# A change to a kernel

A Trainium2 kernel in raw Bass. Each change is traced through the code before it is run; then its result is given, and at the end why.

## The inputs

From the reference program:

~~~python
D_MODEL = 1024
BATCH = 1
SEQ = 128
DEPTH = 2
DEC_BATCH = 1
DEC_SEQ = 256
PAST_LEN = 128
GRID_W = 64
HEAD_DIM = 64
N_HEADS_NA = 8
WIN_ROWS = 8
WIN_COLS = 16
N_HEADS_SWA = 4
N_KV_SWA = 2
SWA_RADIUS = 128
SWA_BLOCK = 128
N_HEADS_RET = 4
RET_CHUNK = 128
CTX_Q_BLOCK = 128
WIDTH_NA = N_HEADS_NA * HEAD_DIM
WIDTH_SWA = N_HEADS_SWA * HEAD_DIM
WIDTH_KV_SWA = N_KV_SWA * HEAD_DIM
WIDTH_RET = N_HEADS_RET * HEAD_DIM
IN_SPLITS = (WIDTH_NA, WIDTH_NA, WIDTH_NA, WIDTH_SWA, WIDTH_KV_SWA, WIDTH_KV_SWA,
             WIDTH_RET, WIDTH_RET, WIDTH_RET, WIDTH_RET, D_MODEL, D_MODEL, D_MODEL)
IN_COLS = sum(IN_SPLITS)
N_GROUPS = 4
EXPERTS_PER_GROUP = 4
N_EXPERTS = N_GROUPS * EXPERTS_PER_GROUP
TOP_K_EXPERT = 2
D_EXPERT = D_MODEL // 4
ROPE_BASE = 10000.0
EPS = 1e-6
kernel_name = "hybrid_dit_natten_swa_retention_hmoe_step"
F32 = jnp.float32
~~~

The reference program's inputs, by name, type and shape:

~~~text
x_prompt: float32 [1, 128, 1024]
x_sample: float32 [1, 256, 1024]
c: float32 [1, 1024]
cache_na_k: float32 [1, 2, 8, 128, 64]
cache_na_v: float32 [1, 2, 8, 128, 64]
cache_swa_k: float32 [1, 2, 2, 128, 64]
cache_swa_v: float32 [1, 2, 2, 128, 64]
state_ret: float32 [1, 2, 2, 4, 64, 64]
c_ctx: float32 [1024]
ada_w: float32 [2, 1024, 6144]
ada_b: float32 [2, 6144]
norm1_g: float32 [2, 1024]
norm2_g: float32 [2, 1024]
w_in: float32 [2, 1024, 6144]
na_rpb: float32 [2, 8, 15, 31]
swa_sink: float32 [2, 4]
ret_decay: float32 [2, 2, 4]
ret_norm_g: float32 [2, 256]
w_br_na: float32 [2, 512, 1024]
w_br_swa: float32 [2, 256, 1024]
w_br_ret: float32 [2, 256, 1024]
w_out: float32 [2, 1024, 1024]
router_group_w: float32 [2, 1024, 4]
router_group_b: float32 [2, 4]
router_expert_w: float32 [2, 1024, 16]
router_expert_b: float32 [2, 16]
w_gate: float32 [2, 16, 1024, 256]
w_up: float32 [2, 16, 1024, 256]
w_down: float32 [2, 16, 256, 1024]
final_norm_g: float32 [1024]
~~~

## The kernel

This version passes the check below. Parts that the changes do not touch are left out, as marked.

~~~python
from contextlib import ExitStack
import numpy as np
import concourse.bass as bass
from concourse import mybir
F32 = mybir.dt.float32
F32R = mybir.dt.float32r
U32 = mybir.dt.uint32
I32 = mybir.dt.int32
ALU = mybir.AluOpType
ACT = mybir.ActivationFunctionType
AX_X = mybir.AxisListType.X
P = 128
D = 1024
DEPTH = 2
TILES = 3
TOK = TILES * P
KT = D // P
GRID_W = 64
HD = 64
HEADS_NA, HEADS_SWA, KV_SWA, HEADS_RET = 8, 4, 2, 4
WIN_COLS, WIN_ROWS = 16, 8
RPB_W = 2 * WIN_COLS - 1
RPB = (2 * WIN_ROWS - 1) * RPB_W
GRID_ROWS = 256 // GRID_W
N_EXP, N_GRP, D_EXP = 16, 4, 256
IN_COLS = 6144
EPS = 1e-6
NEG = -1e30
EXTRA = 5
BLOCKS = N_EXP + EXTRA
QA, KA, VA, QS, KS, VS, QR, KR, VR, GR = 0, 512, 1024, 1536, 1792, 1920, 2048, 2304, 2560, 2816
Z_COLS = 3072
CH = 256
SLOTS = 4
Z_CHUNKS = Z_COLS // CH
G_CHUNKS = (IN_COLS - Z_COLS) // CH
LAYER_CHUNKS = 6 * 4 + Z_CHUNKS + G_CHUNKS + 4 + 4 + 2 * N_EXP + N_EXP
SLOT_LOADS = 16 * LAYER_CHUNKS // SLOTS
BIAS_W = P + 6 * GRID_W
C_IDENT, C_COS, C_SIN = 0, 128, 192
C_COLMASK = 256
C_SWAMASK = 320
C_POS = 1088
C_IOTA = 1092
C_TURN = 1108
C_BEFORE = 1236
C_ONE = 1364
C_BLOCK = 1365
C_GROUP = 1381
C_LANE = 1383
C_TOKEN = 1511
C_BLOCKS = 1514
C_END = 1536
C_MASKF, C_MASKB, C_DIFFF, C_DIFFB = 1536, 1664, 1792, 1920
C_ALL = 2048
# ... lines 56 to 94 left out
def build(nc, a, out):
    ctx = ExitStack()
    with ctx:
        def sb(name, shape, dtype=F32):
            return ctx.enter_context(nc.sbuf_tensor(name, shape, dtype))
        def sem(name):
            return ctx.enter_context(nc.semaphore(name))
# ... lines 102 to 109 left out
        def gate_tile(f):
            at = 9216 + f * TOK
            if f >= 16:
                at = (1 + (f - 16) % 4 // 2) * Z_COLS + (KA if f < 20 else KR) + (f % 2) * TOK
            return arena[:, at:at + TOK]
# ... lines 115 to 132 left out
        lane = arena[:, 12432:12438].rearrange("p (k t) -> p k t", k=2)
        first = arena[:, 12438:12444].rearrange("p (k t) -> p k t", k=2)
        at_lane = arena[:, 12448:13216].rearrange("p (k t n) -> p k t n", k=2, t=TILES)
        at_block = arena[:, 13216:13348].rearrange("p (k t n) -> p k t n", k=2, t=TILES)
# ... lines 137 to 200 left out
        slot_i = ctx.enter_context(nc.sbuf_tensor("slot_i", [P, 2, TILES], U32))
        token_i = ctx.enter_context(nc.sbuf_tensor("token_i", [P, 22], U32))
        extra_i = ctx.enter_context(nc.sbuf_tensor("extra_i", [1, 8], I32))
        fing = biasT[:, 0:D]
        ps = ctx.enter_context(nc.psum_tensor("ps", [P, 8, 512], F32))
        ident = cst[:, C_IDENT:C_IDENT + P]
        init_loaded = sem("init_loaded")
        INIT_LOADS = 5
        x_loaded = sem("x_loaded")
        SMALL_L = 16 * 27
# ... lines 211 to 217 left out
        ADA = 12
# ... lines 219 to 226 left out
        POOL_L = 3
# ... lines 228 to 231 left out
        hT_act = sem("hT_act")
        split_hi, split_lo = sem("split_hi"), sem("split_lo")
        whi_ready, wlo_ready = sem("whi_ready"), sem("wlo_ready")
        QUARTERS = 4 * (Z_CHUNKS + G_CHUNKS + 4)
        quarter_done = sem("quarter_done")
        QD = 3 * (Z_CHUNKS + G_CHUNKS + 4)
# ... lines 238 to 240 left out
        KV_L = 5 * 16
        rot_act = sem("rot_act")
        rot_dve = sem("rot_dve")
        RD = 6
# ... lines 245 to 249 left out
        BIAS_L = 2 + HEADS_NA
# ... lines 251 to 275 left out
        GT = 24
# ... lines 277 to 314 left out
        DVE_CHAIN = 138
# ... lines 316 to 319 left out
        GROUPS = [(t, kind) for t in range(TILES) for kind in range(3)]
        SCALED = (0, 1, 2, 3, 8, 9, 13, 14)
        POSITION = [0, 2, 1, 3]
        SEG = {}
# ... lines 324 to 328 left out
        BR_EXTRA = 32
        SLOT_LAYER = SLOT_LOADS + BR_EXTRA
        def moe_seq(u):
            return 0 if u < 0 else 2 + 3 * u
        def moe_down_seq(u):
            return 3 * (u + 1) + 4
        def blocks(l, i, u):
            return l * N_EXP + i * 4 + (u + 1)
        passed = sem("passed")
        def wait_apart(eng, semaphore, value):
            eng.wait_ge(semaphore, value)
            eng.sem_inc(passed, 1)
        SPLIT = {"z": 0, "g": Z_CHUNKS, "out": Z_CHUNKS + G_CHUNKS}
        def hi_quarter(eng, l, seg, i, u, q):
            n = SPLIT[seg] + u + 1
            slot = (u + 1) % SLOTS
            if q == 0:
                eng.wait_ge(slot_loaded[slot], l * SLOT_LAYER + i * 16 + 16 * (SEG[seg] // SLOTS + (u + 1) // SLOTS + 1)
                            + (BR_EXTRA if seg == "out" else 0))
            if q == 1:
                eng.wait_ge(chunk_done, l * LAYER_CHUNKS + i * SLOTS + (SEG[seg] + SLOTS + u + 1))
            else:
                eng.wait_ge(quarter_done, l * QD + i * 12 + (3 * n + max(q - 1, 0) + 1))
            eng.activation(w_hi[:, q % 2], ring[:, slot, 2 * q:2 * q + 2, :], ACT.Copy).then_inc(whi_ready, 1)
        def lo_quarter(eng, l, seg, i, u, q):
            n = SPLIT[seg] + u + 1
            eng.wait_ge(whi_ready, l * QUARTERS + i * 16 + (4 * n + q + 1))
            eng.tensor_tensor(w_lo[:, q % 2], ring[:, (u + 1) % SLOTS, 2 * q:2 * q + 2, :], w_hi[:, q % 2].bitcast(F32),
                              ALU.subtract).then_inc(wlo_ready, 1)
        def split_segment(quarter, eng, l, seg, after, first=0):
            for q in range(first, 4):
                quarter(eng, l, seg, 0, -1, q)
            with eng.Fori(0, G_CHUNKS // SLOTS - 1) as i:
                for u in range(4):
                    for q in range(4):
                        quarter(eng, l, seg, i, u, q)
                        if q == 1:
                            after(i, u - 1)
            for u in range(3):
                for q in range(4):
                    quarter(eng, l, seg, G_CHUNKS // SLOTS - 1, u, q)
                    if q == 1:
                        after(G_CHUNKS // SLOTS - 1, u - 1)
            after(G_CHUNKS // SLOTS - 1, 2)
        INTER = {1: (3, 0), 2: (4, 1)}
        block = ctx.enter_context(nc.Block())
        @block.sync
        def _(sp):
# ... lines 377 to 384 left out
            def put(slot, src, l, seq):
                sp.wait_ge(chunk_done, l * LAYER_CHUNKS + (seq + 1))
                sp.dma_start(ring[:, slot] if src.shape[1] == KT else
                             ring[:, slot].rearrange("p k c -> p (k c)").rearrange("p (j n) -> p j n", n=D),
                             src).then_inc(slot_loaded[slot], 16)
            with sp.Fori(0, DEPTH) as l:
                seq = [0]
                def columns(w, first, count, rows="(p k) c -> p k c"):
                    base = seq[0]
                    with sp.Fori(0, count // SLOTS) as i:
                        for s in range(SLOTS):
                            col = sp.snap(i * (SLOTS * CH) + (first + s * CH))
                            kw = {"k": KT} if rows.startswith("(p k)") else {"p": P}
                            src = w[bass.ds(l, 1)].rearrange("a r c -> (a r) c").rearrange(rows, **kw)[:, :, bass.ds(col, CH)]
                            put(s, src, l, i * SLOTS + (base + s))
                    seq[0] += count
# ... lines 401 to 414 left out
                def expert(name, e, slot, i, n):
                    w = a[name].rearrange("l e r c -> (l e) r c")[bass.ds(e, 1)]
                    w = w.rearrange("a (p j) c -> p (a j) c", j=2) if name == "w_down" else \
                        w.rearrange("a (p k) c -> p (a k) c", k=KT)
                    put(slot, w, l, i * 12 + (SEG["moe"] + n))
# ... lines 420 to 422 left out
                def step(i, u):
                    n = moe_seq(u)
                    e = sp.snap(l * N_EXP + i * 4 + (u + 1))
                    expert("w_gate", e, n % SLOTS, i, n)
                    expert("w_up", e, (n + 1) % SLOTS, i, n + 1)
                    before = sp.snap(l * N_EXP + i * 4 + u)
                    expert("w_down", before, (n + 2) % SLOTS, i, n + 2)
# ... lines 430 to 438 left out
                with sp.If(extra > 0):
                    wait_apart(sp, chunk_done, l * LAYER_CHUNKS + (LAYER_CHUNKS + SLOTS))
                    for n in range(EXTRA):
                        owner_of = sp.value_load(extra_i[0:1, n + 1:n + 2], min_val=0, max_val=N_EXP - 1)
                        e = sp.snap(l * N_EXP + owner_of)
                        if n:
                            wait_apart(sp, ov_y, l * EXTRA + n)
                        for slot, name in enumerate(("w_gate", "w_up", "w_down")):
                            w = a[name].rearrange("l e r c -> (l e) r c")[bass.ds(e, 1)]
                            if name == "w_down":
                                sp.dma_start(ring[:, slot].rearrange("p k c -> p (k c)").rearrange("p (j n) -> p j n", n=D),
                                             w.rearrange("a (p j) c -> p (a j) c", j=2)).then_inc(ov_w, 16)
                            else:
                                sp.dma_start(ring[:, slot], w.rearrange("a (p k) c -> p (a k) c", k=KT)).then_inc(ov_w, 16)
                    wait_apart(sp, ov_y, l * EXTRA + EXTRA)
                with sp.Else():
                    sp.sem_inc(ov_w, 16 * 3 * EXTRA)
                assert seq[0] == LAYER_CHUNKS
        @block.tensor
        def _(pe):
            def loaded(seg, l, i, s, more=0):
                first = 16 * (SEG[seg] // SLOTS + 1 + more) + (BR_EXTRA if SEG[seg] >= SEG["br"] else 0)
                pe.wait_ge(slot_loaded[s], l * SLOT_LAYER + i * 16 + first)
            def columns_of_mod(l, section, which):
                pe.wait_ge(ada_row, l * ADA + 2 * section + 4 + 1)
                for sec in range(2):
                    for k in range(KT):
                        mm = pe.matmul(ps[:, 7, (sec * KT + k) * 2:(sec * KT + k) * 2 + 2],
                                       mrow[:, sec * D + k:(sec + 1) * D:KT], cst[:, C_GROUP:C_GROUP + 2],
                                       start=True, stop=True)
                mm.then_inc(mod_psum, 1)
            def broadcast_gate(l, section):
                pe.wait_ge(ada_row, l * ADA + 2 * section + 2 + 1)
                for cnd in range(2):
                    for half in range(2):
                        pe.matmul(ps[:, 4 + 2 * cnd + half, :], cst[:, C_GROUP + cnd:C_GROUP + cnd + 1].to_broadcast([P, P]),
                                  mrow[:, half * 512:(half + 1) * 512], start=True, stop=True).then_inc(gb_psum, 1)
            def norm_transposes(l, section, which):
                pe.wait_ge(xn_ready, l * XN + 3 * which + 3)
                pe.wait_ge(ada_row, l * ADA + 2 * section + 4 + 1)
                for k in range(KT):
                    if k == KT - 1:
                        columns_of_mod(l, section, which)
                        pe.wait_ge(mod_ready, l * MODR + 2 * which + 2)
                    for t in range(TILES):
                        mm = pe.transpose(ps[:, k, t * P:(t + 1) * P], xn[:, t, k:D:KT], ident)
                    mm.then_inc(xT_psum, 1)
                pe.wait_ge(hT_dve, l * HT + 8 * which + 8)
                wait_apart(pe, hT_act, l * HT + 8 * which + 8)
            pe.wait_ge(init_loaded, 16 * INIT_LOADS)
            pe.wait_ge(init_dve, 3)
            with pe.Fori(0, DEPTH) as l:
                def ada_rows(seg, count, b0=0):
                    for i in range(count):
                        for s in range(SLOTS):
                            loaded(seg, l, i, s)
                            for k in range(KT):
                                g = 32 * (k % 4)
                                mm = pe.matmul(ps[g:g + 32, b0 + 2 * i + s // 2, (s % 2) * CH:(s % 2 + 1) * CH], cond32[:, k, :],
                                               ring[:, s, k, :], start=(k < 4), stop=(k >= 4), tile_position=(0, g))
                            mm.then_inc(chunk_done, 1)
                ada_rows("ada0", 2)
                norm_transposes(l, 0, 0)
                wait_apart(pe, split_lo, l * 4 + 4)
                with pe.Fori(0, Z_CHUNKS // SLOTS) as i:
                    for s in range(SLOTS):
                        b = 3 * (s % 2)
                        if s % 2 == 0:
                            pe.wait_ge(zt_dve, l * ZD + i * 2 + s // 2 + 1)
                        else:
                            pe.wait_ge(zt_act, l * ZD + i * 2 + s // 2 + 1)
                        for q in range(4):
                            pe.wait_ge(wlo_ready, l * QUARTERS + i * 16 + (4 * s + q + 1))
                            for t in range(TILES):
                                for k in range(2 * q, 2 * q + 2):
                                    for n, (hx, wx) in enumerate(((h_hi, w_hi), (h_hi, w_lo), (h_lo, w_hi))):
                                        mm = pe.matmul(ps[:, b + t, 0:CH], hx[:, k, t * P:(t + 1) * P], wx[:, q % 2, k % 2, :],
                                                       start=(k == 0 and n == 0), stop=(k == KT - 1 and n == 2))
                            mm.then_inc(quarter_done if q < 3 else chunk_done, 1)
                pe.wait_ge(zt_dve, l * ZD + ZD + 1)
                pe.wait_ge(zt_act, l * ZD + ZD + 1)
                pe.wait_ge(small_loaded, l * SMALL_L + SMALL_L)
                for h in range(HEADS_NA):
                    pe.matmul(ps[:, h, 0:384], cst[:, C_TURN:C_TURN + P], bias_turned[:, h, :],
                              start=True, stop=True).then_inc(bias_psum, 1)
                pe.wait_ge(bias_ready, l * BIAS_L + BIAS_L)
                for u in range(TP):
                    if u == 10:
                        pe.wait_ge(rot_dve, l * RD + RD)
                        pe.wait_ge(rot_act, l * 2 + 2)
                    if u >= 8:
                        pe.wait_ge(*((t_dve, l * TD + ((u - 8) // 2 + 1)) if u % 2 == 0 else
                                     (t_act, l * TA + ((u - 8) // 2 + 1))))
                    b = u % 8
                    if u == 8:
                        for j in range(4):
                            mm = pe.transpose(ps[:, b, j * P:(j + 1) * P],
                                              cache_k[:, 2 * j:2 * j + 2, :].rearrange("p h d -> p (h d)"), ident)
                    elif u == 9:
                        mm = pe.transpose(ps[:, b, 0:P], cache_k[:, 8:10, :].rearrange("p h d -> p (h d)"), ident)
                    else:
                        v = u if u < 8 else u - 2
                        for t in range(TILES):
                            if v < 8:
                                src = zt[:, t, QA + v * P:QA + (v + 1) * P]
                            elif v < 11:
                                src = rot[:, t, (v - 8) * P:(v - 7) * P]
                            else:
                                src = zt[:, t, QR + (v - 11) * P:QR + (v - 10) * P]
                            mm = pe.transpose(ps[:, b, t * P:(t + 1) * P], src, ident)
                    mm.then_inc(t_psum, 1)
                pe.wait_ge(t_dve, l * TD + TD)
                pe.wait_ge(t_act, l * TA + TA)
                def heads_of(g):
                    t, kind = GROUPS[g]
                    for j in range(4):
                        if kind < 2:
                            h = 4 * kind + j
                            hp, qb, kb, cb = HD * (h % 2), h // 2, 4 + h // 2, h // 2
                            v0, vc = VA + h * HD, h
                        else:
                            pos = POSITION[j]
                            hp, qb, kb, cb = HD * (pos % 2), 8 + pos // 2, 10, 4
                            v0, vc = VS + (j // 2) * HD, 8 + j // 2
                        yield t, j, hp, qb, kb, cb, v0, vc
                def scores(g):
                    t, kind = GROUPS[g]
                    heads = list(heads_of(g))
                    order = (0, 2, 1, 3) if kind == 2 else (0, 1, 2, 3)
                    def product(j, keys, at, n):
                        _, _, hp, qb, kb, cb, _, _ = heads[j]
                        k = kcT[hp:hp + HD, cb, :] if keys == "context" else qkT[hp:hp + HD, kb, (0 if t == 0 else P):(P if t == 0 else TOK)]
                        return pe.matmul(ps[:, j, at:at + n], qkT[hp:hp + HD, qb, t * P:(t + 1) * P], k, start=True, stop=True)
                    if g >= 1:
                        pe.wait_ge(s_ready, l * SU + 4 * g)
                    if t == 0:
# ... lines 575 to 583 left out
                def prob_transposes(g, j):
                    t = GROUPS[g][0]
                    u = 4 * g + j
                    pe.wait_ge(exp_ready, l * SU + (u + 1))
                    if u >= 2:
                        pe.wait_ge(pT_ready, l * SU + (u - 1))
                    for c in range(1 if t == 0 else 3):
                        mm = pe.transpose(ps[:, 4 + u % 2, c * P:(c + 1) * P], sbuf_s[:, g % 2, j, c * P:(c + 1) * P], ident)
                    mm.then_inc(pt_psum, 1)
# ... lines 593 to 671 left out
                for j in range(KT):
                    s = j // 2
                    b = 3 * (j % 2)
                    if j % 2 == 0:
                        first = 16 * (SEG["br"] // SLOTS) + 48
                        pe.wait_ge(slot_loaded[s], l * SLOT_LAYER + first)
                    if j == 0:
                        pe.wait_ge(gb_ready, l * GB + 4)
# ... lines 680 to 734 left out
                def inputs_turned(i, u):
                    buf = (u + 1) % 4
                    pe.wait_ge(xg_loaded[buf], l * 64 + i * 16 + 16 * ((u + 1) // 4 + 1))
                    if u >= 0:
                        pe.wait_ge(hg_act, blocks(l, i, u))
                        pe.wait_ge(hg_dve, blocks(l, i, u))
                    for k in range(KT):
                        mm = pe.transpose(ps[:, k // 4, (k % 4) * P:(k % 4 + 1) * P], xg[:, buf, k * P:(k + 1) * P], ident)
                    mm.then_inc(xgT_psum, 1)
# ... lines 744 to 756 left out
                def activations_turned(i, u):
                    pe.wait_ge(a_made, blocks(l, i, u) + 2)
                    for j in range(2):
                        mm = pe.transpose(ps[:, 4, j * P:(j + 1) * P], act_a[:, (u + 1) % 2, j:CH:2], ident)
                    mm.then_inc(aT_psum, 1)
                def down(i, u, last=False):
                    pe.wait_ge(aTs_ready, blocks(l, i, u) + 1)
                    pe.wait_ge(y_act, blocks(l, i, u) + 1)
                    pe.wait_ge(y_dve, blocks(l, i, u) + 1)
                    n = 11 if last else moe_down_seq(u)
                    loaded("moe", l, i * 3, n % SLOTS, n // SLOTS)
                    w = ring[:, n % SLOTS].rearrange("p k c -> p (k c)").rearrange("p (j n) -> p j n", n=D)
                    for half in range(2):
                        for j in range(2):
                            mm = pe.matmul(ps[:, 5 + half, :], aTs[:, (u + 1) % 2, j, :], w[:, j, half * 512:(half + 1) * 512],
                                           start=(j == 0), stop=(j == 1))
                        mm.then_inc(y_psum if half == 0 else chunk_done, 1)
# ... lines 774 to 825 left out
        def _(dve):
            count = [0]
            def link(ins):
                count[0] += 1
                ins.then_inc(dve_chain, 1)
            def linked(l):
                dve.wait_ge(dve_chain, l * DVE_CHAIN + count[0])
            def bcast(ap, shape, axis):
                return ap.unsqueeze(axis).to_broadcast(shape)
            dve.wait_ge(init_loaded, 16 * INIT_LOADS)
            dve.memset(mhalf[:, :], -0.5)
            dve.memset(zero1[:, :], 0.0)
            dve.memset(cond32[:, :, 2:32], 0.0)
            dve.scalar_tensor_tensor(out=lgt[:, 1, :], in0=lgt[:, 0, :], scalar=-1.0, in1=lgt[:, 0, :],
                                     op0=ALU.mult, op1=ALU.max).then_inc(init_dve, 1)
            dve.wait_ge(act_init, 1)
            dve.scalar_tensor_tensor(out=cond[:, :, :].rearrange("p k c -> p c k"), in0=condt[:, :, :], scalar=1.0, in1=condr[:, :, :],
                                     op0=ALU.add, op1=ALU.mult).then_inc(init_dve, 1)
            dve.wait_ge(init_dve, 2)
            dve.tensor_scalar(cond32[:, :, 0:2], cond[:, :, :], 0.5, None, ALU.mult).then_inc(init_dve, 1)
            dve.wait_ge(act_init, 3)
            dve.scalar_tensor_tensor(out=lg[:, :], in0=lgt[:, 0, :], scalar=0.0, in1=lgt[:, 3, :],
                                     op0=ALU.min, op1=ALU.subtract).then_inc(init_dve, 1)
            dve.wait_ge(init_dve, 4)
            lgv = lg[:, :].rearrange("p (l r h) -> p l r h", l=DEPTH, r=2)
            for d in range(2):
                dve.tensor_scalar(qdec[:, :, d, :], lgv[:, :, d, :], cst[:, C_POS + d:C_POS + d + 1], None,
                                  ALU.mult).then_inc(init_dve, 1)
                dve.tensor_scalar(kdec[:, :, d, :], lgv[:, :, d, :], cst[:, C_POS + 2 + d:C_POS + 3 + d], None,
                                  ALU.mult).then_inc(init_dve, 1)
                rows = slice(d * HD, (d + 1) * HD)
                dve.tensor_scalar(cdl[rows, :, :, :], lgv[rows, :, :, d:4:2], float(P), None,
                                  ALU.mult).then_inc(init_dve, 1)
            dve.wait_ge(act_init, 22)
            dve.tensor_scalar(kdec[:, :, :, :], kdec[:, :, :, :], HD ** -0.5, None, ALU.mult).then_inc(init_dve, 1)
            decv = dec[:, :, :, :].rearrange("p l h q -> p (l h) q")
            back = work[:, 0:1024].rearrange("p (n q) -> p n q", q=P)
            dve.tensor_tensor(decv, decv, bcast(once[:, 0:128], [P, 8, P], 1), ALU.mult).then_inc(init_dve, 1)
            dve.tensor_tensor(back, back, bcast(once[:, 128:256], [P, 8, P], 1), ALU.mult).then_inc(init_dve, 1)
            dve.wait_ge(init_dve, 13)
            dve.tensor_tensor(decv, decv, back, ALU.add).then_inc(init_dve, 1)
            dve.wait_ge(init_dve, 14)
            with dve.Fori(0, DEPTH) as l:
                def done(seg, n):
                    dve.wait_ge(chunk_done, l * LAYER_CHUNKS + (SEG[seg] + SLOTS) + n)
                def ada_rows(seg, count, b0=0):
                    for n in range(2 * count):
                        done(seg, 2 * (n + 1))
                        dve.tensor_copy(mrow[:, n * 512:(n + 1) * 512], ps[:, b0 + n, :]).then_inc(ada_row, 1)
                def gate_rows(which):
                    dve.wait_ge(adab_loaded, l * 64 + 32 * (which + 1))
                    for n in range(4):
                        dve.wait_ge(gb_psum, l * GB + 4 * which + n + 1 + 1)
                        row = gb[:, n // 2, (n % 2) * 512:(n % 2 + 1) * 512]
                        dve.tensor_tensor(row, row, ps[:, 4 + n, :], ALU.add).then_inc(gb_ready, 1)
                def modulation_columns(which):
                    dve.wait_ge(mod_psum, l * MODP + which + 1)
                    dve.wait_ge(gains_loaded, l * 64 + 64)
                    v = ps[:, 7, 0:32].rearrange("p (s k c) -> p s k c", s=2, c=2)
                    link(dve.tensor_tensor(scale[:, :, :], v[:, 1], bcast(modb[:, 2 * which + 1, :], [P, KT, 2], 2), ALU.add))
                    dve.tensor_tensor(shift[:, :, :], v[:, 0], bcast(modb[:, 2 * which, :], [P, KT, 2], 2),
                                      ALU.add).then_inc(mod_ready, 1)
                    linked(l)
                    dve.scalar_tensor_tensor(out=scale[:, :, :], in0=scale[:, :, :], scalar=1.0,
                                             in1=bcast(gain[:, which, :], [P, KT, 2], 2),
                                             op0=ALU.add, op1=ALU.mult).then_inc(mod_ready, 1)
                def norm(which):
                    dve.wait_ge(rstd_ready, l * RS + which + 1)
                    for t in range(TILES):
                        dve.tensor_scalar(xn[:, t, :], x[:, t, :], rstd[:, t:t + 1], None, ALU.mult).then_inc(xn_ready, 1)
                    ada_rows("ada3" if which else "ada0", 2)
                    modulation_columns(which)
                    dve.wait_ge(mod_ready, l * MODR + 2 * which + 2)
                    for k in range(0, KT, 2):
                        dve.wait_ge(xT_psum, l * XT + 8 * which + k + 1)
                        for c, (n0, n1) in enumerate(((0, P), (P, TOK))):
                            dve.tensor_scalar(hT[:, k, n0:n1], ps[:, k, n0:n1], scale[:, k, c:c + 1], shift[:, k, c:c + 1],
                                              ALU.mult, ALU.add).then_inc(hT_dve, 1)
                norm(0)
                for r in range(4):
                    dve.wait_ge(split_hi, l * 4 + r + 1)
                    dve.tensor_tensor(h_lo[:, 2 * r:2 * r + 2, :], hT[:, 2 * r:2 * r + 2, :],
                                      h_hi[:, 2 * r:2 * r + 2, :].bitcast(F32), ALU.subtract).then_inc(split_lo, 1)
                def even_products(i, u):
                    if (u + 1) % 2 == 0:
                        done("z", i * SLOTS + (u + 2))
                        dve.tensor_copy(zt[:, :, bass.ds(i * (SLOTS * CH) + (u + 1) * CH, CH)],
                                        ps[:, 0:3, 0:CH]).then_inc(zt_dve, 1)
                split_segment(lo_quarter, dve, l, "z", even_products)
                for q in range(2):
                    lo_quarter(dve, l, "g", 0, -1, q)
                for h in range(HEADS_NA):
                    dve.wait_ge(bias_psum, l * HEADS_NA + h + 1)
                    dve.tensor_tensor(biasT[:, h * BIAS_W + P:(h + 1) * BIAS_W].rearrange("p (s c) -> p s c", s=6),
                                      ps[:, h, 0:384].rearrange("p (s c) -> p s c", s=6),
                                      bcast(cst[:, C_COLMASK:C_COLMASK + GRID_W], [P, 6, GRID_W], 1),
                                      ALU.add).then_inc(bias_ready, 1)
                dve.wait_ge(zt_dve, l * ZD + ZD + 1)
                dve.wait_ge(zt_act, l * ZD + ZD + 1)
                for n, (odd, tab) in enumerate(((0, C_COS), (1, C_SIN), (0, C_SIN), (1, C_COS))):
                    src = zt[:, 1:3, QS + odd:QS + 384:2].rearrange("p t (h i) -> p t h i", i=32)
                    tabs = bcast(cst[:, tab:tab + 64].rearrange("p (t i) -> p t i", t=2), [P, 2, 6, 32], 2)
                    link(dve.tensor_tensor(rprod[:, n], src, tabs, ALU.mult))
                linked(l)
                for odd in range(2):
                    op = ALU.add if odd else ALU.subtract
                    for t in range(2):
                        o = rot[:, 1 + t, odd:256:2].rearrange("p (ha hb i) -> p hb ha i", ha=2, hb=2)
                        i0, i1 = (rprod[:, 2 * odd + m, t, 0:4, :].rearrange("p (hb ha) i -> p hb ha i", ha=2) for m in range(2))
                        dve.tensor_tensor(o, i0, i1, op).then_inc(rot_dve, 1)
                    dve.tensor_tensor(rot[:, 1:3, 256 + odd:384:2].rearrange("p t (h i) -> p t h i", i=32),
                                      rprod[:, 2 * odd, :, 4:6, :], rprod[:, 2 * odd + 1, :, 4:6, :], op).then_inc(rot_dve, 1)
                for u in range(0, TP, 2):
                    dve.wait_ge(t_psum, l * TP + u + 1)
                    if u == 8:
                        dve.tensor_copy(kcT[:, 0:4, :].rearrange("p b n -> p (b n)"), ps[:, 0, :]).then_inc(t_dve, 1)
                        continue
                    v = u if u < 8 else u - 2
                    dve.tensor_scalar(qkT[:, v, :], ps[:, u % 8, 0:TOK], HD ** -0.5 if v in SCALED else 1.0, None,
                                      ALU.mult).then_inc(t_dve, 1)
                dve.wait_ge(bias_ready, l * BIAS_L + BIAS_L)
                dve.wait_ge(small_loaded, l * SMALL_L + SMALL_L)
                def maxima(g):
                    t, kind = GROUPS[g]
                    if g >= 2:
                        dve.wait_ge(pt_psum, l * SU + 4 * (g - 1))
                    for j in range(4):
                        wait_apart(dve, s_psum, l * SU + 4 * g + ((0, 2, 3, 3)[j] if kind == 2 else j) + 1)
                        w = P if t == 0 else 384
                        h = 4 * kind + j if kind < 2 else 0
                        if kind == 2 and t:
                            add = cst[:, C_SWAMASK + 384 * (t - 1):C_SWAMASK + 384 * t]
                        else:
                            b0 = h * BIAS_W + (0, 256, 0)[t]
                            add = biasT[:, b0:b0 + w]
                        dve.tensor_tensor_reduce(sbuf_s[:, g % 2, j, 0:w], ps[:, (4 * g + j) % 4, 0:w], add, 1.0, NEG,
                                                 ALU.add, ALU.max, mx[:, g % 2, j:j + 1]).then_inc(s_ready, 1)
                    dve.wait_ge(s_ready, l * SU + 4 * g + 4)
                    if kind == 2:
                        link(dve.tensor_tensor(mx[:, g % 2, :], mx[:, g % 2, :], sink[:, :], ALU.max))
                        linked(l)
                        link(dve.tensor_scalar(nmx[:, g % 2, :], mx[:, g % 2, :], -1.0, None, ALU.mult))
                        linked(l)
                        dve.tensor_tensor(sk[:, g % 2, :], sink[:, :], nmx[:, g % 2, :], ALU.add).then_inc(nmax_ready, 1)
                    else:
                        dve.tensor_scalar(nmx[:, g % 2, :], mx[:, g % 2, :], -1.0, None, ALU.mult).then_inc(nmax_ready, 1)
                def normalise(g):
                    t, kind = GROUPS[g]
                    dve.wait_ge(exp_ready, l * SU + 4 * g + 4)
                    if kind == 2:
                        dve.wait_ge(sink_exp, l * 3 + t + 1)
                        link(dve.tensor_tensor(den[:, g % 2, :], den[:, g % 2, :], sk[:, g % 2, :], ALU.add))
# ... lines 978 to 990 left out
                def diagonal(bank, i, par):
                    v = ps[par * HD:(par + 1) * HD, bank, :].rearrange("p (i b e) -> p i b e", i=2, b=2)
                    return v[:, i, :, par * HD:(par + 1) * HD]
# ... lines 994 to 1007 left out
                def by_parity(ap, n):
                    return ap.rearrange("p (b r n) -> p r b n", b=2, n=n)
# ... lines 1010 to 1019 left out
                def head_view(ap):
                    return ap.rearrange("p (h d) -> p h d", d=HD)
                for t in range(TILES):
# ... lines 1023 to 1040 left out
                    else:
                        ins.then_inc(ret_read, 1)
                lo_quarter(dve, l, "g", 0, -1, 2)
                linked(l)
                dve.wait_ge(ret_read, l + 1)
                link(dve.tensor_tensor(ret_u, ret_o, ret_o, ALU.mult))
                linked(l)
                dve.tensor_reduce(ssq12[:, :], head_view(ret_u), AX_X, ALU.add).then_inc(ret_ssq, 1)
                lo_quarter(dve, l, "g", 0, -1, 3)
                dve.wait_ge(rsq_ready, l * 1 + 1)
                link(dve.tensor_tensor(head_view(ret_o), head_view(ret_o), bcast(rstd12[:, :], [P, 12, HD], 2), ALU.mult))
# ... lines 1052 to 1059 left out
                dve.scalar_tensor_tensor(out=zt[:, :, QR:QR + 256], in0=ro3, scalar=0.5,
                                         in1=ret_u.rearrange("p (t c) -> p t c", t=TILES),
                                         op0=ALU.mult, op1=ALU.mult).then_inc(ro_ready, 1)
                split_segment(lo_quarter, dve, l, "g", lambda i, u: None, first=4)
                for j in range(0, KT, 2):
                    dve.wait_ge(ot_psum, l * KT + j + 1)
# ... lines 1066 to 1070 left out
                def z_rest(j):
                    dve.wait_ge(z_hi, l * 8 + j + 1)
                    dve.tensor_tensor(h_lo[:, j, :], zT[:, j, :], h_hi[:, j, :].bitcast(F32), ALU.subtract).then_inc(z_lo, 1)
                for j in range(KT):
# ... lines 1075 to 1092 left out
                    if j:
                        z_rest(j - 1)
                lo_quarter(dve, l, "out", 0, -1, 0)
                z_rest(KT - 1)
                dve.wait_ge(gb_ready, l * GB + 4)
# ... lines 1098 to 1113 left out
                for s in range(4):
                    for q in range(4):
                        if s or q:
                            lo_quarter(dve, l, "out", 0, s - 1, q)
                        if s and q == 1:
                            x_update(s - 1)
# ... lines 1120 to 1125 left out
                def one_hot(values, n, iota, maximum, tmp, idx, out_hot):
                    link(dve.tensor_reduce(maximum, values, AX_X, ALU.max))
                    linked(l)
                    link(dve.tensor_tensor(tmp, values, bcast(maximum, [P, TILES, n], 2), ALU.is_equal))
                    linked(l)
                    link(dve.scalar_tensor_tensor(out=tmp, in0=tmp, scalar=-99.0, in1=bcast(iota, [P, TILES, n], 1),
                                                  op0=ALU.mult, op1=ALU.add))
                    linked(l)
                    link(dve.tensor_reduce(idx, tmp, AX_X, ALU.min))
                    linked(l)
                    link(dve.tensor_tensor(out_hot, tmp, bcast(idx, [P, TILES, n], 2), ALU.is_equal))
                    linked(l)
# ... lines 1138 to 1213 left out
                linked(l)
                link(dve.tensor_tensor(first, slot_f[:, :, :], lane, ALU.subtract))
                linked(l)
                for k in range(2):
                    for t in range(TILES):
                        dve.tensor_scalar(at_block[:, k, t, :], cst[:, C_BLOCKS:C_BLOCKS + 22], first[:, k, t:t + 1],
                                          cst[:, C_TOKEN + t:C_TOKEN + t + 1], ALU.is_equal, ALU.mult).then_inc(places_ready, 1)
                        dve.tensor_scalar(at_lane[:, k, t, :], cst[:, C_LANE:C_LANE + P], lane[:, k, t:t + 1], None,
# ... lines 1222 to 1238 left out
                def inputs_copied(i, u):
                    dve.wait_ge(xgT_psum, blocks(l, i, u) + 1)
                    dve.tensor_copy(hgT[:, (u + 1) % 2, 4:8, :].rearrange("p k n -> p (k n)"), ps[:, 1, :]).then_inc(hg_dve, 1)
                def activated(i, u):
                    par = (u + 1) % 2
                    dve.wait_ge(th_ready, blocks(l, i, u) + 1)
                    dve.scalar_tensor_tensor(out=act_t[:, par], in0=act_t[:, par], scalar=1.0, in1=ps[:, 2 + par, 0:CH],
                                             op0=ALU.add, op1=ALU.mult).then_inc(e_mul, 1)
                    dve.wait_ge(e_mul, blocks(l, i, u) + 1)
                    done("moe", i * 12 + moe_seq(u) + 2)
                    dve.tensor_tensor(act_a[:, par], act_t[:, par], ps[:, 2 + par, CH:2 * CH], ALU.mult).then_inc(a_made, 1)
                def activations_copied(i, u):
                    dve.wait_ge(aT_psum, blocks(l, i, u) + 1)
                    dve.tensor_copy(aTs[:, (u + 1) % 2].rearrange("p j n -> p (j n)"), ps[:, 4, 0:CH]).then_inc(aTs_ready, 1)
                def output_copied(i, u, last=False):
                    buf = (u + 1) % 4
                    done("moe", i * 12 + (11 if last else moe_down_seq(u)) + 1)
                    dve.wait_ge(y_free, blocks(l, i, u) + 1)
                    dve.tensor_copy(yb[:, buf, 512:D], ps[:, 6, :]).then_inc(y_dve, 1)
# ... lines 1258 to 1317 left out
        def _(act):
            act.wait_ge(init_loaded, 16 * INIT_LOADS)
            act.activation(condt[:, :, :], condr[:, :, :], ACT.Tanh, scale=0.5).then_inc(act_init, 1)
            act.wait_ge(init_dve, 1)
            act.activation(lgt[:, 2, :], lgt[:, 1, :], ACT.Exp, scale=-1.0).then_inc(act_init, 1)
            act.wait_ge(act_init, 2)
            act.activation(lgt[:, 3, :], lgt[:, 2, :], ACT.Ln, bias=1.0).then_inc(act_init, 1)
            act.wait_ge(init_dve, 10)
            act.activation(qdec[:, :, :, :], qdec[:, :, :, :], ACT.Exp).then_inc(act_init, 1)
            act.activation(kdec[:, :, :, :], kdec[:, :, :, :], ACT.Exp).then_inc(act_init, 1)
            act.activation(cdec[:, :, :, :], cdl[:, :, :, :], ACT.Exp).then_inc(act_init, 1)
            for ll in range(DEPTH):
                for h in range(4):
                    n = ll * 8 + h
                    act.activation(dec[:, ll, h, :], once[:, 256:384], ACT.Exp,
                                   scale=lg[:, n:n + 1]).then_inc(act_init, 1)
                    act.activation(work[:, (ll * 4 + h) * P:(ll * 4 + h + 1) * P], once[:, 384:512], ACT.Exp,
                                   scale=lg[:, n + 4:n + 5]).then_inc(act_init, 1)
            act.dma_start(x[:, 0, :], a["x_prompt"][0]).then_inc(x_loaded, 16)
            act.dma_start(x[:, 1:3, :], a["x_sample"][0].rearrange("(t p) d -> p t d", p=P)).then_inc(x_loaded, 16)
            act.wait_ge(x_loaded, 32)
            act.wait_ge(init_dve, 14)
            def squares(ready):
                act.wait_ge(*ready)
                for t in range(TILES):
                    act.activation(xn[:, t, :], x[:, t, :], ACT.Square, accum_out=ssq[:, t:t + 1]).then_inc(ssq_ready, 1)
            with act.Fori(0, DEPTH) as l:
                def done(seg, n):
                    act.wait_ge(chunk_done, l * LAYER_CHUNKS + (SEG[seg] + SLOTS) + n)
                squares((x_ready, l * XR + 1))
                row = bass.ds(l, 1)
                for n, name in enumerate(("norm1_g", "norm2_g")):
                    act.dma_start(gain[:, n, :], a[name][row].rearrange("a (p k) -> p (a k)", k=KT)).then_inc(gains_loaded, 16)
                for n in range(2):
                    act.dma_start(modb[:, 2 * n:2 * n + 2, :], a["ada_b"][row, 3 * D * n:3 * D * n + 2 * D].rearrange("a (s p k) -> p (a s) k", s=2, k=KT)
                                  ).then_inc(gains_loaded, 16)
                loads = [
                    (rw[:, :, 0:4], a["router_group_w"][row].rearrange("a (p k) c -> p (a k) c", k=KT)),
                    (rw[:, :, 4:20], a["router_expert_w"][row].rearrange("a (p k) c -> p (a k) c", k=KT)),
                    (rb[:, 0:4], a["router_group_b"][row].to_broadcast([P, 4])),
                    (rb[:, 4:20], a["router_expert_b"][row].to_broadcast([P, 16])),
                    (ret_g, a["ret_norm_g"][row].to_broadcast([P, 256])),
                    (sink[:, :], a["swa_sink"][row].to_broadcast([P, 4])),
                    (cache_k[:, 0:8, :], a["cache_na_k"][0][row].rearrange("a h s d -> s (a h) d")),
                    (cache_k[:, 8:10, :], a["cache_swa_k"][0][row].rearrange("a h s d -> s (a h) d")),
                    (cache_v[:, 0:8, :], a["cache_na_v"][0][row].rearrange("a h s d -> s (a h) d")),
                    (cache_v[:, 8:10, :], a["cache_swa_v"][0][row].rearrange("a h s d -> s (a h) d")),
                    (state0[:, :, :, :].rearrange("p r b e -> p (r b) e"),
                     a["state_ret"][0][row].rearrange("a r h d e -> (a r h d) e").rearrange("(n p) e -> p n e", p=P)),
                ]
                for dst, src in loads:
                    act.dma_start(dst, src).then_inc(small_loaded, 16)
                for rp in range(2):
                    for h in range(HEADS_NA):
                        off = l * (HEADS_NA * RPB) + (h * RPB + (5 - rp) * RPB_W + WIN_COLS - GRID_W)
                        src = bass.AP(tensor=a["na_rpb_flat"].tensor, offset=off,
                                      ap=[[1, GRID_W], [RPB_W, 6], [1, GRID_W]])
                        act.dma_start(bias_turned[rp * GRID_W:(rp + 1) * GRID_W, h, :].rearrange("p (s c) -> p s c", s=6),
                                      src).then_inc(small_loaded, 16)
                def norm(which):
                    act.wait_ge(mod_ready, l * MODR + 2 * which + 2)
                    for k in range(1, KT, 2):
                        act.wait_ge(xT_psum, l * XT + 8 * which + k + 1)
                        for c, (n0, n1) in enumerate(((0, P), (P, TOK))):
                            act.activation(hT[:, k, n0:n1], ps[:, k, n0:n1], ACT.Identity, scale=scale[:, k, c:c + 1],
                                           bias=shift[:, k, c:c + 1]).then_inc(hT_act, 1)
                norm(0)
                for r in range(4):
                    act.wait_ge(hT_dve, l * HT + 2 * r + 2)
                    act.wait_ge(hT_act, l * HT + 2 * r + 2)
                    act.activation(h_hi[:, 2 * r:2 * r + 2, :], hT[:, 2 * r:2 * r + 2, :], ACT.Copy).then_inc(split_hi, 1)
                def odd_products(i, u):
                    if (u + 1) % 2 == 1:
                        done("z", i * SLOTS + (u + 2))
                        act.activation(zt[:, :, bass.ds(i * (SLOTS * CH) + (u + 1) * CH, CH)], ps[:, 3:6, 0:CH],
                                       ACT.Copy).then_inc(zt_act, 1)
                split_segment(hi_quarter, act, l, "z", odd_products)
                for q in range(2):
                    hi_quarter(act, l, "g", 0, -1, q)
                act.wait_ge(bias_psum, l * HEADS_NA + HEADS_NA)
                act.wait_ge(zt_dve, l * ZD + ZD + 1)
                act.wait_ge(zt_act, l * ZD + ZD + 1)
                act.activation(rot[:, 0, 0:256].rearrange("p (ha hb i) -> p hb ha i", ha=2, hb=2),
                               zt[:, 0, QS:QS + 256].rearrange("p (hb ha i) -> p hb ha i", ha=2, hb=2), ACT.Copy).then_inc(rot_act, 1)
                act.activation(rot[:, 0, 256:384], zt[:, 0, KS:KS + P], ACT.Copy).then_inc(rot_act, 1)
                for u in range(1, TP, 2):
                    act.wait_ge(t_psum, l * TP + u + 1)
                    if u == 9:
                        act.activation(kcT[:, 4, :], ps[:, 1, 0:P], ACT.Copy).then_inc(t_act, 1)
                        continue
                    v = u if u < 8 else u - 2
                    act.activation(qkT[:, v, :], ps[:, u % 8, 0:TOK], ACT.Copy,
                                   scale=HD ** -0.5 if v in SCALED else 1.0).then_inc(t_act, 1)
                def exp(g, j):
                    t, kind = GROUPS[g]
                    w = P if t == 0 else 384
                    if j == 0:
                        act.wait_ge(nmax_ready, l * NG + g + 1)
                    act.activation(sbuf_s[:, g % 2, j, 0:w], sbuf_s[:, g % 2, j, 0:w], ACT.Exp,
                                   bias=nmx[:, g % 2, j:j + 1], accum_out=den[:, g % 2, j:j + 1]).then_inc(exp_ready, 1)
                    if kind == 2 and j == 3:
                        act.activation(sk[:, g % 2, :], sk[:, g % 2, :], ACT.Exp).then_inc(sink_exp, 1)
                def copy(g, j):
                    w = P if GROUPS[g][0] == 0 else 384
                    u = 4 * g + j
                    act.wait_ge(pt_psum, l * SU + u + 1)
                    if u >= 2:
                        act.wait_ge(pv_done, l * SU + u - 1)
                    act.activation(pT[:, u % 2, 0:w], ps[:, 4 + u % 2, 0:w], ACT.Copy).then_inc(pT_ready, 1)
                for j in range(4):
                    exp(0, j)
                for g in range(NG):
                    copy(g, 0)
                    copy(g, 1)
                    for j in range(4):
                        if g + 1 < NG:
                            exp(g + 1, j)
                        if j < 2:
                            copy(g, j + 2)
                act.activation(tgr, zt[:, :, GR:GR + 256], ACT.Tanh, scale=0.5).then_inc(tgr_ready, 1)
                def gates(i, u):
                    c = u + 1
                    done("g", i * SLOTS + c + 1)
                    for j in range(2):
                        f = 2 * c + j
                        dst = gate_tile(16 + f) if isinstance(i, int) else arena[:, bass.ds(i * (8 * TOK) + (9216 + f * TOK), TOK)]
                        act.activation(dst, ps[:, f, 0:TOK], ACT.Tanh, scale=0.5).then_inc(gate_ready, 1)
                for q in range(2, 4):
                    hi_quarter(act, l, "g", 0, -1, q)
                split_segment(hi_quarter, act, l, "g", gates, first=4)
                for j in range(1, KT, 2):
                    act.wait_ge(ot_psum, l * KT + j + 1)
                    act.activation(oT[:, j, :], ps[:, j, 0:TOK], ACT.Copy).then_inc(ot_act, 1)
                hi_quarter(act, l, "out", 0, -1, 0)
                for j in range(KT):
                    act.wait_ge(zT_ready, l * 8 + j + 1)
                    act.activation(h_hi[:, j, :], zT[:, j, :], ACT.Copy).then_inc(z_hi, 1)
                for s in range(4):
                    for q in range(4):
                        if s or q:
                            hi_quarter(act, l, "out", 0, s - 1, q)
                squares((x_ready, l * XR + 1 + 1))
                norm(1)
# ... lines 1461 to 1468 left out
                def inputs_copied(i, u):
                    act.wait_ge(xgT_psum, blocks(l, i, u) + 1)
                    act.activation(hgT[:, (u + 1) % 2, 0:4, :].rearrange("p k n -> p (k n)"), ps[:, 0, :],
                                   ACT.Copy).then_inc(hg_act, 1)
                def gate_tanh(i, u):
                    par = (u + 1) % 2
                    if u >= 0:
                        act.wait_ge(a_made, blocks(l, i, u))
                    done("moe", i * 12 + moe_seq(u) + 2)
                    act.activation(act_t[:, par], ps[:, 2 + par, 0:CH], ACT.Tanh, scale=0.5).then_inc(th_ready, 1)
                def output_copied(i, u):
                    buf = (u + 1) % 4
                    act.wait_ge(y_psum, blocks(l, i, u) + 1)
                    act.wait_ge(y_free, blocks(l, i, u) + 1)
                    act.activation(yb[:, buf, 0:512], ps[:, 5, :], ACT.Copy).then_inc(y_act, 1)
# ... lines 1484 to 1517 left out
            def root(n, ready, src, mid, dst, width, mean, signal):
                wait_apart(pool, *ready)
                pool.tensor_scalar(mid[:, :], src[:, :], 1.0 / mean, EPS, ALU.mult, ALU.add).then_inc(pool_step, 1)
                pool.wait_ge(pool_step, n)
                pool.tensor_tensor(dst[:, :], mid[:, :], mhalf[:, 0:width], ALU.pow).then_inc(signal, 1)
# ... lines 1523 to 1526 left out
                def gate_bias(section):
                    for c in range(2):
                        pool.dma_start(gb[:, c, :], a["ada_b"][bass.ds(l, 1), section * D:(section + 1) * D].to_broadcast([P, D])
                                       ).then_inc(adab_loaded, 16)
# ... lines 1531 to 1559 left out
                def load_block(b):
                    pool.indirect_dma_start(xg[:, b % 4, :], None, a["xs"],
                                            bass.IndirectOffsetOnAxis(ap=token_i[:, b:b + 1], axis=0)).then_inc(xg_loaded[b % 4], 16)
# ... lines 1563 to 1597 left out
_OUTS = {"y_prompt": (1, 128, 1024), "y_sample": (1, 256, 1024), "new_na_k": (1, 2, 8, 128, 64),
         "new_na_v": (1, 2, 8, 128, 64), "new_swa_k": (1, 2, 2, 128, 64), "new_swa_v": (1, 2, 2, 128, 64),
         "new_state": (1, 2, 2, 4, 64, 64)}
def kernel(**inputs):
# ... lines 1602 to 1609 left out
    for name, v in laid.items():
        arrays[f"in_{name}"] = v
        args[name] = nc.dram_tensor(f"in_{name}", v.shape, mybir.dt.from_np(v.dtype), kind="ExternalInput").ap()
    for name, shape in _OUTS.items():
        outs[name] = nc.dram_tensor(f"out_{name}", shape, F32, kind="ExternalOutput").ap()
    for name, rows in (("xs", TOK), ("ys", BLOCKS * P)):
        args[name] = nc.dram_tensor(f"scratch_{name}", (rows, D), F32, kind="Internal").ap()
# ... lines 1617 to 1620 left out
~~~

## The check

Each version is built for the chip and then run in the instruction-level simulator with its race detector on. The run must end, and the outputs must be finite and agree with the reference within bounds. A version can fail by a data race, a semaphore race, a deadlock, NaN or inf, wrong values, a read of memory that it has not written, or a refusal by the build. The simulator fills memory that was never written with NaN and refuses most reads of bytes that still belong to an earlier tile. The race detector takes semaphore waits and drains, with what follows from them, as order. Queue order serves between TensorE's matmuls and transposes, except in the row-tile case below; on another engine it does not order a compute instruction's write after an earlier compute instruction's read, whatever the distance. It also counts as data races, when nothing orders them, two engines on one PSUM bank and 32-partition quadrant, reads included; two matmuls from different row tiles of one tiling mode into one bank and quadrant; and two Pool instructions in which different Q7 cores both read or both write the same 16 partitions, the cores being counted from each operand's start partition. A wait on an engine's compute instruction covers its earlier compute instructions. Most reads of SBUF or PSUM bytes last written under another tensor's name are refused, padding included.

## Change 1, to the kernel above

~~~diff
--- before.py
+++ after.py
@@ -894,6 +894,9 @@
                     for t in range(TILES):
                         dve.tensor_scalar(xn[:, t, :], x[:, t, :], rstd[:, t:t + 1], None, ALU.mult).then_inc(xn_ready, 1)
                     ada_rows("ada3" if which else "ada0", 2)
+                    if which == 0:
+                        for q in range(2):
+                            lo_quarter(dve, l, "z", 0, -1, q)
                     modulation_columns(which)
                     dve.wait_ge(mod_ready, l * MODR + 2 * which + 2)
                     for k in range(0, KT, 2):
~~~

### Trace

1. The diff has one hunk, in the VectorE `norm(which)`. After `ada_rows` and before `modulation_columns`, for `which == 0`, it adds `lo_quarter(dve, l, "z", 0, -1, q)` for q = 0, 1. Each call waits on `whi_ready`, reads `ring[:, 0, 2q:2q+2, :]` and `w_hi[:, q % 2]`, writes `w_lo[:, q % 2]` and increments `wlo_ready`. Nothing is removed. The later `split_segment(lo_quarter, dve, l, "z", even_products)` keeps `first=0`.

2. Wait values of the added calls. With seg "z", `SPLIT["z"] = 0` and u = -1, `n = SPLIT[seg] + u + 1` is 0. The wait is `eng.wait_ge(whi_ready, l * QUARTERS + i * 16 + (4 * n + q + 1))`. `QUARTERS = 4 * (12 + 12 + 4)` = 112. For l = 0 the values are 1 (q = 0) and 2 (q = 1). For l = 1 they are 113 and 114.

3. Who increments `whi_ready`? In the printed lines only `hi_quarter` does, through `eng.activation(w_hi[:, q % 2], ...).then_inc(whi_ready, 1)`. ScalarE calls it per layer as follows.
- "z": 4 + 2·16 + 12 = 48.
- "g": 2 + 2 + 44 = 48.
- "out": 1 + 15 = 16.
The sum is 112, equal to `QUARTERS`, so the printed calls account for every increment of a layer. Any increment of it ahead of these would stand in lines left out. The unchanged segment's first wait also asks for 1 in layer 0 and must be met by the first `w_hi` copy, since it guards the read of that copy. That fixes the start value at 0.

4. Where does the first increment stand in ScalarE's stream? The order in layer 0 is `squares`, the small loads, `norm(0)`, the four `h_hi` copies, and only then `split_segment(hi_quarter, act, l, "z", odd_products)`. The diff does not touch the ScalarE block. ScalarE's `norm(0)` opens with `act.wait_ge(mod_ready, l * MODR + 2 * which + 2)`, a value of 2 for l = 0, which = 0. The Trainium skill, page "PSUM — Partial Sum Buffer", states that the ScalarE and VectorE queues are strict FIFO, so the `w_hi` copy does not start before that wait is met.

5. Who raises `mod_ready` to 2? `modulation_columns(which)` on VectorE carries two increments. One is on the `shift` add and one is on the final `scalar_tensor_tensor` into `scale`, each `.then_inc(mod_ready, 1)`. `MODR` is defined in lines left out. The form `2 * which + 2` matches two increments per call with the count starting at 0, so 2 is reached only after both instructions of `modulation_columns(0)`. After the change, that call sits behind the two added `lo_quarter` calls in VectorE's stream.

6. Does the chain close into a cycle? Layer 0, by hand:
- VectorE finishes the three `xn` writes and the four `ada_rows` copies (`ada_row` rises by 4), then stops at `whi_ready >= 1`.
- ScalarE finishes `squares` and issues its loads, then stops at `mod_ready >= 2`.
- TensorE does transposes k = 0..6 and `columns_of_mod`, increments `mod_psum`, then stops at `pe.wait_ge(mod_ready, l * MODR + 2 * which + 2)`.
- `mod_ready` needs VectorE to pass its wait, and `whi_ready` needs ScalarE to pass its wait.
ScalarE's later waits repeat the dependence. `act.wait_ge(hT_dve, l * HT + 2 * r + 2)` needs VectorE's `hT` writes and `xT_psum` reaching 8 needs TensorE past `mod_ready`, all behind the added wait. Even a different reading of `MODR` leaves the `hT_dve` edge in place, so the cycle holds on every schedule.

7. Could an added access run before the stop? Each `tensor_tensor` follows its own `wait_ge`, and the first wait is never met. Neither reads `ring` or `w_hi`, and neither writes `w_lo`. No race and no unwritten read arises from them.

8. The operands of the added instructions come from the same function with the same arguments as the first two calls in `split_segment`. They are two SBUF inputs starting at partition 0 and an SBUF output, which is legal for VectorE. No memory is added.

9. A second fault lies further on. `split_segment` for "z" still runs q = 0..3, so `wlo_ready` would rise 114 times per layer against `QUARTERS` = 112. TensorE's `pe.wait_ge(wlo_ready, l * QUARTERS + i * 16 + (4 * s + q + 1))` would then pass two quarters early. For s = 0, q = 2 the value 3 would be met by the repeated q = 0, before `w_lo[:, 0]` holds quarter 2. That would be a race, but execution stops at step 6 before any `wlo_ready` increment.

10. The cycle between VectorE's `whi_ready >= 1` and ScalarE's `mod_ready >= 2` is certain and is met in layer 0, ahead of the miscounted `wlo_ready`. The other engines drain what they can under the waits of the passing version and then block on `chunk_done` and similar counts. The forecast is a deadlock.

Verdict before the run: it deadlocks (chance of passing: 2 in 100).

### Result

The version deadlocked.

~~~text
DeadlockException: Deadlock detected!
simulate(): machine quiescent with 12 timeline(s) still parked — deadlock:
  Core 0: DVE waits for ACT, ACT waits for DVE.
  The program has branches, so an instruction said to be still to come may never run.
  Core 0: DVE is stuck at I-3528 (TensorTensor, kernel.py:356): whi_ready (Sem127) is 0 and must be >= 1. ACT I-5521 (Activation, kernel.py:352) would add 1, but comes 22 instructions after I-5480, where ACT is stuck; 79 more instructions would add to it.
  Core 0: ACT is stuck at I-5480 (RegisterAlu, just before kernel.py:1385): mod_ready (Sem114) is 0 and must be >= 2. DVE I-3540 (TensorTensor, kernel.py:886) would add 1, but comes 5 instructions after I-3528, where DVE is stuck; 3 more instructions would add to it.
  Core 0: PE is stuck at I-966 (Matmult, kernel.py:484): mod_ready (Sem114) is 0 and must be >= 2. DVE I-3540 (TensorTensor, kernel.py:886) would add 1, but comes 5 instructions after I-3528, where DVE is stuck; 3 more instructions would add to it.
  Core 0: SP is stuck at I-7117 (FusedRegOps, just before kernel.py:387): chunk_done (Sem108) is 12 and must be >= 13. PE I-847 (M
~~~

## Trying a fix

Step 6 found the cycle: DVE I-3528 waits for `whi_ready` 1, while ACT I-5480 and PE I-966 wait for `mod_ready` 2. Step 9 found the hidden double count. ScalarE must supply both z quarters before `norm(0)`, and both split segments must resume at quarter 2.

~~~diff
--- before.py
+++ after.py
@@ -915,5 +915,5 @@
                         dve.tensor_copy(zt[:, :, bass.ds(i * (SLOTS * CH) + (u + 1) * CH, CH)],
                                         ps[:, 0:3, 0:CH]).then_inc(zt_dve, 1)
-                split_segment(lo_quarter, dve, l, "z", even_products)
+                split_segment(lo_quarter, dve, l, "z", even_products, first=2)
                 for q in range(2):
                     lo_quarter(dve, l, "g", 0, -1, q)
@@ -1385,4 +1385,6 @@
                             act.activation(hT[:, k, n0:n1], ps[:, k, n0:n1], ACT.Identity, scale=scale[:, k, c:c + 1],
                                            bias=shift[:, k, c:c + 1]).then_inc(hT_act, 1)
+                for q in range(2):
+                    hi_quarter(act, l, "z", 0, -1, q)
                 norm(0)
                 for r in range(4):
@@ -1395,5 +1397,5 @@
                         act.activation(zt[:, :, bass.ds(i * (SLOTS * CH) + (u + 1) * CH, CH)], ps[:, 3:6, 0:CH],
                                        ACT.Copy).then_inc(zt_act, 1)
-                split_segment(hi_quarter, act, l, "z", odd_products)
+                split_segment(hi_quarter, act, l, "z", odd_products, first=2)
                 for q in range(2):
                     hi_quarter(act, l, "g", 0, -1, q)
~~~

The early ScalarE quarters need only the loaded slot, the old buffer readers and the eight ada0 chunks, none of which needs `mod_ready`. Both quarter semaphores again rise by 112 per layer, in the same order. The remaining risk is storage: the places of `w_hi` and `w_lo` are left out, and an overlap with `xn` or another tensor live in the norm would now race. That is less likely than a pass. Chance of passing: 77 in 100.

The patched version passed the check.

The run confirms that the cycle and the second count are both mended; on a chip the patched version was not run. The patch cures the fault, keeps both early VectorE quarters and adds no order beyond what they need. The forecast's worry about where `w_hi` and `w_lo` lie rested on left-out lines, and no race showed. The two early copies could also stand inside ScalarE's `norm(which)` for `which == 0`, ahead of its wait. No hunk was tested alone.

## Why change 1 failed

The rule comes from the code and the message: an increment placed behind a wait in its own engine's stream cannot come until that wait is met. Before the change the VectorE wait was safe because it stood after `norm(0)`, past both `mod_ready` increments.

A chip would hang too (not run): the Trainium skill, "Debugging Trainium Hangs", names unsatisfiable semaphore waits as a cause.

The trace in hindsight. Step 6 decided it, built on steps 4 and 5, and all three hold. Step 3's start value of `whi_ready` and step 5's start value of `mod_ready` rested on left-out lines; the message shows both counts at 0. The value of `MODR` is multiplied by l = 0 here, so it plays no part in the deadlock. Its 1 + 79 instructions that add to `whi_ready` match 32 + 32 + 16 printed `hi_quarter` calls with each loop body counted once. Its 1 + 3 for `mod_ready` match two calls of two increments. Step 9's race on `w_lo` was not run, since the deadlock came first; the patched version does not have that miscount.

To carry over. When a consumer's wait is moved earlier in one engine's stream in raw Bass, list the waits that stand before the matching increment on the producing engine and check whether any needs, directly or through another engine, an increment now behind the moved wait. Then recount the per-layer increments against the constant, since a call copied earlier is counted twice unless it leaves its old place.
